# A change to a kernel

A Trainium2 kernel in Tile. Each change is traced through the code before it is run; then its result is given, and at the end why.

## The inputs

From the reference program:

~~~python
D_MODEL = 1024
BATCH = 1
SEQ = 2048
DEPTH = 1
D_CONV = 1024
CONV_WIDTH = 31
RWKV_HEAD = 64
RWKV_HEADS = D_MODEL // RWKV_HEAD
D_RWKV = RWKV_HEADS * RWKV_HEAD
DECAY_LORA = 64
AAA_LORA = 64
TS_WIDTH = 3 * D_RWKV + DECAY_LORA + AAA_LORA
SPLITS = (D_CONV, 2 * D_CONV, 3 * D_CONV, 3 * D_CONV + TS_WIDTH, 3 * D_CONV + TS_WIDTH + D_RWKV, 3 * D_CONV + TS_WIDTH + D_RWKV + D_MODEL)
D_IN = 3 * D_CONV + TS_WIDTH + D_RWKV + 2 * D_MODEL
RWKV_SPLITS = (D_RWKV, 2 * D_RWKV, 3 * D_RWKV, 3 * D_RWKV + DECAY_LORA)
RMS_EPS = 1e-6
LN_EPS = 1e-5
GN_EPS = 64e-5
L2_EPS = 1e-12
kernel_name = 'hybrid_conformer_conv_rwkv7_adaln'
_drawn_inputs = setup_inputs
def setup_inputs(seed: int = 0) -> dict:
    key = jax.random.key(seed)
    ks = jax.random.split(key, 24)
    f32 = jnp.float32
    nrm = lambda k, shape, s: jax.random.normal(k, shape, f32) * s
    L = DEPTH
    return {
        'x': nrm(ks[0], (BATCH, SEQ, D_MODEL), 1.0),
        'c': nrm(ks[1], (BATCH, D_MODEL), 1.0),
        'ada_w': nrm(ks[2], (L, D_MODEL, 3 * D_MODEL), 0.5 * D_MODEL ** -0.5),
        'ada_b': nrm(ks[3], (L, 3 * D_MODEL), 0.01),
        'norm_g': 1.0 + nrm(ks[4], (L, D_MODEL), 0.1),
        'w_in': nrm(ks[5], (L, D_MODEL, D_IN), D_MODEL ** -0.5),
        'conv_k': nrm(ks[6], (L, CONV_WIDTH, D_CONV), CONV_WIDTH ** -0.5),
        'conv_b': nrm(ks[7], (L, D_CONV), 0.01),
        'conv_ln_g': 1.0 + nrm(ks[8], (L, D_CONV), 0.1),
        'conv_ln_b': nrm(ks[9], (L, D_CONV), 0.01),
        'w_conv_out': nrm(ks[10], (L, D_CONV, D_MODEL), D_CONV ** -0.5),
        'rwkv_mu': jax.random.uniform(ks[11], (L, TS_WIDTH), f32, 0.0, 1.0),
        'rwkv_w0': jax.random.uniform(ks[12], (L, D_RWKV), f32, -6.0, -1.0),
        'rwkv_w2': nrm(ks[13], (L, DECAY_LORA, D_RWKV), 0.1 * DECAY_LORA ** -0.5),
        'rwkv_a0': nrm(ks[14], (L, D_RWKV), 0.1),
        'rwkv_a2': nrm(ks[15], (L, AAA_LORA, D_RWKV), 0.5 * AAA_LORA ** -0.5),
        'rwkv_k_k': 0.85 + nrm(ks[16], (L, D_RWKV), 0.05),
        'rwkv_k_a': 1.0 + nrm(ks[17], (L, D_RWKV), 0.05),
        'rwkv_r_k': nrm(ks[18], (L, RWKV_HEADS, RWKV_HEAD), 0.1),
        'rwkv_gn_g': 1.0 + nrm(ks[19], (L, D_RWKV), 0.1),
        'rwkv_gn_b': nrm(ks[20], (L, D_RWKV), 0.01),
        'w_rwkv_out': nrm(ks[21], (L, D_RWKV, D_MODEL), D_RWKV ** -0.5),
        'w_out': nrm(ks[22], (L, D_MODEL, D_MODEL), D_MODEL ** -0.5),
        'final_g': 1.0 + nrm(ks[23], (D_MODEL,), 0.1),
    }
def setup_inputs(seed=0):
    import zlib
    import numpy as np
    out = dict(_drawn_inputs(seed))
    spreads = {}
    factors = {'ada_b': 8.0,
     'conv_b': 8.0,
     'conv_ln_g': 7.354,
     'conv_ln_b': 64.0,
     'rwkv_w2': 8.0,
     'rwkv_a0': 8.0,
     'rwkv_k_k': 5.188,
     'rwkv_k_a': 5.671,
     'rwkv_gn_g': 5.049,
     'rwkv_gn_b': 64.0}
    for name, (base, spread) in spreads.items():
        noise = np.random.default_rng([zlib.crc32(name.encode()), seed]).standard_normal(out[name].shape)
        drawn = base * np.exp(spread * noise) if base else spread * noise
        out[name] = __import__('jax').numpy.asarray(drawn.astype(out[name].dtype))
    for name, factor in factors.items():
        out[name] = (out[name] * factor).astype(out[name].dtype)
    return out
~~~

## The kernel

This version passes the check below. Parts that the changes do not touch are left out, as marked.

~~~python
import math
from contextlib import ExitStack
import concourse.bass as bass
import concourse.tile as tile
from concourse import mybir
from concourse.masks import make_identity
from concourse._compat import with_exitstack
F32 = mybir.dt.float32
F32R = mybir.dt.float32r
I32 = mybir.dt.int32
AF = mybir.ActivationFunctionType
ALU = mybir.AluOpType
AX = mybir.AxisListType
PSUM = bass.MemoryType.PSUM
DRAM = bass.MemoryType.DRAM
P = 128
D = 1024
KT = D // P
TB = 512
NTT = TB // P
CH = 64
NCH = TB // CH
CONVW = 31
HALO = CONVW - 1
DECAY = 0.5 * math.exp(-0.5)
RMS_EPS, LN_EPS, GN_EPS, L2_EPS = 1e-6, 1e-5, 64e-5, 1e-12
BKB, T2B, OCB = 1, 2, 2
KRB, TKB, ASB = 4, 3, 4
HP = 3000
WDVE, WSH = 6, 0
W2 = 4
HB = 8
HXB = 6
PXB, PAB = 1, 3
VVT, SHT, RKT, RHT, YT = "r", "sh", "k", "sh", "M"
ORD = (0, 0, 1, 0, 1, 1)
OE, LE, CE = 0, 0, 1
WLL = 1
TRE = 1
MS, MS2 = 2, 1
WB, WSB = 6, 2
OPAD, MOFF = 64, 16
KEPT = ("in",)
def lplan(t):
    n = {"c": 0, "g": 0}
    r = []
    for part in t.split():
        l = []
        for w in part:
            if w != "-":
                l.append(("1234" if w == "g" else w, n[w]))
                n[w] += 1
        r.append(l)
    return r
G4 = "1234"
FIRST = (("1", 0), ("2", 0), ("3", 0), ("4", 0), ("c", 0), ("c", 1), (G4, 1))
NEXT = (("c", 0), ("1342", 0), ("c", 1), ("1342", 1))
FILL0 = (0, 1, 0, 0, 0, 0)
LP = "cgcg cgcg cgcg cc gg"
XN = ((0,), (1,), (2, 3), ())
ZN = ((0, 1, 2), (3, 4, 5), (6, 7), ())
LSQ, LKR, LA2, LVV, LTK, LUV = 6.0, 6.0, 2.4, 4.0, 2.4, 1.5
LCH, LNORM, LXN, LLOW = 3.4, 30.0, 12.0, 8.0
LLD, LST, LDA, LLA, LPO, LDT, LAS, LT1 = 8.0, 3.0, 4.0, 5.0, 36.0, 5.0, 6.0, 3.0
LOOK, DUO, NHF, LHF, LYJ = 13, 2, 9, 5.0, 34.0
LOOK3, LSD = 80, 2.6
NPB = 4
HPP, HPC, HPX = 4000, 8000, 6000
T_VAL, T_GATE, T_COG, T_R, T_K, T_V, T_LORA, T_ROG, T_GC, T_GR = 0, 8, 16, 24, 32, 40, 48, 49, 57, 65
VECS = [("c", 8), ("ada_b", 24), ("norm_g", 8), ("conv_b", 8), ("conv_ln_g", 8), ("conv_ln_b", 8),
# ... lines 71 to 76 left out
NV = _o
@with_exitstack
def hybrid_block(ctx: ExitStack, tc: tile.TileContext, x, vecs, convk, w2a2, final_g, ada, w_in, w_co, w_ro, w_o, crow, out,
                 seq=2048, groups=(0, 1, 2, 3), phase2=True, dbg=None):
    nc = tc.nc
    NB = seq // TB
    dbg = dbg or {}
    EN = ENT = {0: nc.gpsimd, 1: nc.vector}
    cst = ctx.enter_context(tc.tile_pool(name="cst", bufs=1))
    whl = ctx.enter_context(tc.tile_pool(name="whl", bufs=2))
    dp = ctx.enter_context(tc.tile_pool(name="dp", bufs=1, space=DRAM))
    xT_dram = [dp.tile([P, KT, TB], F32, name=f"xT{b}", tag=f"xT{b}") for b in range(NB)]
    def scratch(n):
        return [[dp.tile([P, TB], F32, name=f"{n}{b}_{j}", tag=f"{n}{b}_{j}") for j in range(KT)] for b in range(NB)]
    o_dram, bv_dram, ro_dram, y_dram, co_dram, gc_dram, gr_dram = [
        scratch(n) for n in ("o_d", "bv_d", "ro_d", "y_d", "co_d", "gc_d", "gr_d")]
    z_dram, u_dram = [[[dp.tile([P, TB], F32, name=f"{n}{b}_{j}", tag=f"{n}{b}_{j}") for j in range(KT)] for b in range(NPB)]
                      for n in ("z_d", "u_d")]
    grow_d = dp.tile([D], F32, name="grow_d", tag="grow_d")
    srow_d = dp.tile([D], F32, name="srow_d", tag="srow_d")
    ident = cst.tile([P, P], F32, name="ident")
    make_identity(nc, ident)
    v = cst.tile([P, NV], F32, name="v")
    def vc(name, j=None):
        o, w = VOFF[name]
        return v[:, o:o + w] if j is None else v[:, o + j:o + j + 1]
    g_col = cst.tile([P, KT], F32, name="g_col")
    g32 = cst.tile([P, 2, 32], F32, name="g32")
    nc.vector.memset(g32, 0.0)
    hgate_col = g32[:, 0, 0:KT]
    ghalf = cst.tile([P, 2, KT], F32, name="ghalf")
    shift_col = cst.tile([P, KT], F32, name="shift_col")
    ones = cst.tile([P, P], F32, name="ones")
    nc.vector.memset(ones, 1.0 / D)
    def rsqrt(y, x_, pool, eng, t=None):
        if t is None:
            t = pool.tile(list(x_.shape), F32, name="rs_t", tag="rs_t")
        eng.tensor_scalar(out=y.bitcast(I32), in0=x_.bitcast(I32), scalar1=-0.5, scalar2=float(0x5F3759DF),
                          op0=ALU.mult, op1=ALU.add)
        for _ in range(3):
            eng.tensor_tensor(out=t, in0=y, in1=y, op=ALU.mult)
            eng.scalar_tensor_tensor(out=t, in0=t, scalar=-0.5, in1=x_, op0=ALU.mult, op1=ALU.mult)
            eng.scalar_tensor_tensor(out=y, in0=t, scalar=1.5, in1=y, op0=ALU.add, op1=ALU.mult)
    def flat(ap):
        return ap.rearrange("p a b -> p (a b)")
    clock, bank, done, grp, blk = [0.0], [0.0], set(), {}, {}
    def te(us):
        clock[0] += us
        return nc.tensor
    threads, lastpe, starts, look = [], [None], [], [LOOK]
    def behind(i):
        tc.add_manual_dep(i.ins, lastpe[0].name,
                          mybir.DependencyInfo(mybir.DependencyClass.NoSync, mybir.DependencyReason.DATA), reason="order")
    class Thread:
        def __init__(self, gen, rank, hp):
            self.gen, self.rank, self.hp, self.cond, self.delay, self.since = gen, rank, hp, None, 0.0, clock[0]
            threads.append(self)
        def ready(self):
            if self.since is None:
                if not self.cond():
                    return False
                self.since = clock[0]
            return clock[0] >= self.since + self.delay
        def resume(self):
            with tc.high_priority(self.hp):
                r = next(self.gen, None)
            if r is None:
                threads.remove(self)
                return
            self.cond, self.delay = r if isinstance(r, tuple) else (None, r)
            self.since = clock[0] if self.cond is None else None
    def pick(jobs):
        for n, j_ in enumerate(jobs[:look[0]]):
            if j_[2] and (n or not (j_[0] is None or j_[0]())):
                if j_[2] > 1:
                    return None
            elif j_[0] is None or j_[0]():
                return j_
        return None
# ... lines 156 to 174 left out
    def mark(fn, hard=1, gate=None):
        def gen():
            fn()
            return
            yield
        return [gate, gen(), hard]
    def duo(a, b):
        ga, gb = a[1], b[1]
        for _ in range(DUO):
            next(ga)
            yield 1
        ra = rb = 1
        while ra or rb:
            if rb:
                rb = next(gb, None)
                if rb:
                    yield 1
            if ra:
                ra = next(ga, None)
                if ra:
                    yield 1
    wcount = [0]
    wsrc = {"in": w_in, "co": w_co, "ro": w_ro, "o": {(cb, kh): w_o[cb, kh] for cb in range(4) for kh in range(2)}}
    msplit = [MS]
    kept = {}
    later = [(cb, kh) for cb in range(4) for kh in range(2)]
    def ogate(n, half):
        back = kept.setdefault(("o", n), [dp.tile([P, KT, P], F32R, name=f"k{p_}_o{n[0]}_{n[1]}", tag=f"k{p_}_o{n[0]}_{n[1]}")
                                          for p_ in "hl"])
        hs = slice(half * 4, half * 4 + 4)
        st, gr, hi = hx("w_st"), hx("w_gr"), hx("w_hi")
        behind(nc.sync.dma_start(st.rearrange("p (k n) -> p k n", k=4), wsrc["o"][n][:, hs, :]))
        behind(nc.sync.dma_start(gr[:, :256], grow_d[n[0] * 256:n[0] * 256 + 256].unsqueeze(0).broadcast_to([P, 256])))
        yield LLD
        s4 = st.rearrange("p (k n) -> p k n", n=256)
        behind(nc.gpsimd.tensor_tensor(out=s4, in0=s4, in1=gr[:, :256].unsqueeze(1).broadcast_to([P, 2, 256]), op=ALU.mult))
        yield LST
        behind(nc.scalar.copy(hi.bitcast(F32R), st))
        yield 1.0
        behind(nc.gpsimd.tensor_tensor(out=st.bitcast(F32R), in0=st, in1=hi, op=ALU.subtract))
        yield LST
        for d_, s_ in zip(back, (hi, st)):
            behind(nc.sync.dma_start(d_[:, hs, :].bitcast(F32), s_.rearrange("p (k n) -> p k n", k=4)))
    ada_ld, front_ld = [None], []
    def load_w(name, n, hl=None, held=None):
        if hl is None:
            hl = [whl.tile([P, KT, P], F32R, name=n_, tag="w", bufs=WB) for n_ in ("w_hi", "w_lo")]
        hi, lo = hl
        back = kept.get((name, n))
        if back is not None:
            nc.sync.dma_start(hi.bitcast(F32), back[0].bitcast(F32))
            nc.sync.dma_start(lo.bitcast(F32), back[1].bitcast(F32))
            return hi, lo
        wcount[0] -= 1
        lo_eng = nc.vector if wcount[0] >= 0 or name != "in" else nc.gpsimd
        for half in range(2):
            hs = slice(half * 4, half * 4 + 4)
            st = whl.tile([P, KT // 2, P], F32, name="w_st", tag="ws", bufs=WSB)
            ada_ld[0] = nc.sync.dma_start(st, wsrc[name][n][:, hs, :]).ins
            with tc.high_priority(HP):
                nc.scalar.copy(hi[:, hs, :], st)
                lo_eng.tensor_tensor(out=lo[:, hs, :], in0=st, in1=hi[:, hs, :].bitcast(F32), op=ALU.subtract)
        if name in KEPT:
            i = "_".join(str(k) for k in (n if isinstance(n, tuple) else (n,)))
            def store():
                kept[(name, n)] = [dp.tile([P, KT, P], F32R, name=f"k{p_}_{name}{i}", tag=f"k{p_}_{name}{i}") for p_ in "hl"]
                nc.sync.dma_start(kept[(name, n)][0].bitcast(F32), hi.bitcast(F32))
                nc.sync.dma_start(kept[(name, n)][1].bitcast(F32), lo.bitcast(F32))
            if held is None:
                store()
            else:
                held.append(store)
        return hi, lo
    def mm3k(ps, w, a, k):
        (whi, wlo), (ahi, alo) = w, a
        ms = msplit[0]
        NS = TB // ms
        for t, (ww, aa) in enumerate(((whi, ahi), (whi, alo), (wlo, ahi))):
            for q in range(ms):
                qs = slice(q * NS, q * NS + NS)
                lastpe[0] = te(0.113 * 2 / ms).matmul(ps[:, qs], ww[:, k, :], aa[k][:, qs], start=(k == 0 and t == 0 and q == 0),
                                 stop=(k == KT - 1 and t == 2 and q == ms - 1), skip_group_check=ms > 1).ins
    def mm3(ps, w, a):
        for k in range(KT):
            mm3k(ps, w, a, k)
    def swish_y(yj, th, j):
        nc.scalar.activation(th, yj, AF.Tanh, scale=hlg[:, j:j + 1], bias=hlb[:, j:j + 1])
        nc.scalar.activation(yj, yj, AF.Identity, scale=vc("conv_ln_g", j), bias=vc("conv_ln_b", j))
        nc.vector.scalar_tensor_tensor(out=yj, in0=th, scalar=1.0, in1=yj, op0=ALU.add, op1=ALU.mult)
    def ada_cols(srow, pool, tag, bufs, pairs):
        for n, (rows, dsts) in enumerate(pairs):
            if n % 2 == 0:
                both = pool.tile([P, 4, D], F32, name="ada_st", tag=tag, bufs=bufs)
            st = both[:, 2 * (n % 2):2 * (n % 2) + 2, :]
            for m in range(2):
                ada_ld[0] = nc.sync.dma_start(st[:, m, :], ada[rows[m]]).ins
                nc.vector.scalar_tensor_tensor(out=st[:, m, :], in0=st[:, m, :], scalar=1.0, in1=srow, op0=ALU.mult,
                                               op1=ALU.mult, accum_out=dsts[m])
            yield
    def silu_row(srow, tmp):
        nc.sync.dma_start(srow, crow.unsqueeze(0).broadcast_to([P, D]))
        nc.scalar.activation(tmp, srow, AF.Tanh, scale=0.5)
        nc.vector.tensor_scalar(out=tmp, in0=tmp, scalar1=0.5, scalar2=0.5, op0=ALU.mult, op1=ALU.add)
        nc.vector.tensor_tensor(out=srow, in0=srow, in1=tmp, op=ALU.mult)
    def xload0():
        xs = []
        for i in range(NTT // 2):
            xt = l3.tile([P, 2, D], F32, name="x0", tag="uv", bufs=2)
            for m in range(2):
                t0 = (2 * i + m) * P
                nc.sync.dma_start(xt[:, m, :], x[t0:t0 + P, :])
                xs.append(xt[:, m, :])
        return xs
    late, early = ExitStack(), ExitStack()
    pm = ctx.enter_context(tc.tile_pool(name="pm", bufs=2, space=PSUM))
    c1 = late.enter_context(tc.tile_pool(name="c1", bufs=1))
    l3 = late.enter_context(tc.tile_pool(name="l3", bufs=3))
    lt = late.enter_context(tc.tile_pool(name="lt", bufs=2))
    pl = late.enter_context(tc.tile_pool(name="pl", bufs=1, space=PSUM))
    px = late.enter_context(tc.tile_pool(name="px", bufs=PXB, space=PSUM))
    pc = late.enter_context(tc.tile_pool(name="pc", bufs=1, space=PSUM))
    e1 = early.enter_context(tc.tile_pool(name="e1", bufs=1, side="right"))
    xp = early.enter_context(tc.tile_pool(name="xp", bufs=HXB, side="right"))
    hp = early.enter_context(tc.tile_pool(name="hp", bufs=1, side="right"))
    e2 = early.enter_context(tc.tile_pool(name="e2", bufs=2, side="right"))
    pa = late.enter_context(tc.tile_pool(name="pa", bufs=PAB, space=PSUM))
    srow = l3.tile([P, D], F32, name="srow", tag="KR", bufs=KRB)
    stmp = l3.tile([P, D], F32, name="stmp", tag="KR", bufs=KRB)
# ... lines 303 to 306 left out
    hlg = cst.tile([P, KT], F32, name="hlg")
    hlb = cst.tile([P, 32], F32, name="hlb")[:, :KT]
    nc.vector.tensor_scalar(out=hlg, in0=vc("conv_ln_g"), scalar1=0.5, scalar2=None, op0=ALU.mult)
    nc.vector.tensor_scalar(out=hlb, in0=vc("conv_ln_b"), scalar1=0.5, scalar2=None, op0=ALU.mult)
    bones = c1.tile([P, P], F32R, name="bones")
    bf = lt.tile([P, P], F32, name="bf", tag="X", bufs=1)
# ... lines 313 to 316 left out
    wlo = c1.tile([P, 2, P], F32R, name="wlo")
    for i in range(2):
        nc.vector.tensor_scalar(out=wlo[:, i, :], in0=ident, scalar1=0.0, scalar2=None, op0=ALU.mult)
    def headsum(ps, full, hi):
        lo = e1.tile([P, TB], F32R, name="s_lo", tag="sq")
        nc.gpsimd.tensor_tensor(out=lo, in0=full, in1=hi.bitcast(F32), op=ALU.subtract)
        nc.tensor.matmul(ps, bones, hi, start=True, stop=False)
        nc.tensor.matmul(ps, bones, lo, start=False, stop=True)
    hones = bones.bitcast(F32)[:, 0::64]
    keepm = c1.tile([P, TB // 2], mybir.dt.bfloat16, name="keepm")
    nc.vector.memset(keepm, 1.0)
    nc.vector.memset(keepm[:, 0::CH], 0.0)
    maskA = c1.tile([P, 4, CH], F32, name="maskA")
    m64 = lt.tile([64, 2, CH], F32, name="m64", tag="X", bufs=1)
# ... lines 331 to 337 left out
    def dcol(name, src, s1, s2):
        t_ = c1.tile([P, VOFF[src][1]], F32, name=name)
        nc.vector.tensor_scalar(out=t_, in0=vc(src), scalar1=s1, scalar2=s2, op0=ALU.mult, op1=ALU.add)
        return t_
# ... lines 342 to 350 left out
    ck = c1.tile([P, KT, CONVW], F32, name="ck")
    tail = c1.tile([P, KT, HALO], F32, name="tail")
    nc.vector.memset(tail, 0.0)
    carry = [c1.tile([P, 25], F32, name=f"carry{i}") for i in range(2)]
    nc.vector.memset(carry[0], 0.0)
    S = []
    for g in range(4):
        s_ = c1.tile([P, 2, P], F32, name=f"S{g}")
        nc.vector.memset(s_, 0.0)
        S.append(s_)
    def hx(name):
        return xp.tile([P, TB], F32, name=name, tag="hx")
    def xnorm(b, tts, wait):
        yield wait
        for tt in tts:
# ... lines 366 to 368 left out
            ss = e2.tile([P, 8], F32, name="ss")
# ... lines 370 to 381 left out
            for kh in range(2):
# ... lines 383 to 386 left out
                pt = pl.tile([P, 4, P], F32, name="late", tag="late")
# ... lines 388 to 400 left out
    def hsplit(h, k, src):
        hi = hp.tile([P, TB], F32R, name="h_hi", tag="h_hi", bufs=HB)
        lo = hp.tile([P, TB], F32R, name="h_lo", tag="h_lo", bufs=HB)
        with tc.high_priority(HP):
            nc.scalar.copy(hi, src)
            nc.vector.tensor_tensor(out=lo, in0=src, in1=hi.bitcast(F32), op=ALU.subtract)
        h[0].append(hi)
        h[1].append(lo)
    def hprep(b, h):
# ... lines 410 to 416 left out
        for k in range(KT):
            hf.append(hx("hf") if b <= NB else
                      e2.tile([P, TB], F32, name="hf", tag="yj", bufs=1) if k % 2 else
                      e2.tile([P, HALO + TB], F32, name="hf", tag="u")[:, :TB])
# ... lines 421 to 425 left out
    def hprep0(xs, ada_steps):
        ss = e2.tile([P, 5, NTT], F32, name="ss0", tag="ss0", bufs=1)
# ... lines 428 to 435 left out
        dg = e2.tile([P, NTT, P], F32, name="dg", tag="yj", bufs=1)
# ... lines 437 to 440 left out
        wf_, held, first = {}, [], (0, 2, 4, 5)
        for k in range(KT):
# ... lines 443 to 447 left out
            pt = (pl, pc)[k % 2].tile([P, NTT, P], F32, name="ps_x", tag=("late", "acc")[k % 2])
# ... lines 449 to 454 left out
            for i, ti in enumerate(tiles_):
                if k == first[i]:
                    hl = None
                    if i >= 2:
                        hl = [l3.tile([P, KT, P], F32R, name="w_f", tag="tk", bufs=TKB) for _ in range(4 - i)]
                        if i == 3:
                            hl.append(lt.tile([P, KT, P], F32R, name="w_f", tag="La", bufs=1))
# ... lines 462 to 464 left out
                    front[ti] = fp_.tile([P, TB], F32, name="ps_f", tag=ft_)
# ... lines 466 to 469 left out
        for ti in tiles_:
# ... lines 471 to 478 left out
    def shifted(b, ps, mi, dst):
        t1 = e2.tile([P, TB], F32, name="t1", tag="t2", bufs=T2B)
        nc.scalar.activation(t1, ps, AF.Identity, scale=mu1[:, mi:mi + 1])
        mu = vc("rwkv_mu", mi)
        nc.vector.scalar_tensor_tensor(out=dst[:, 1:], in0=ps[:, 0:TB - 1], scalar=mu, in1=t1[:, 1:],
                                       op0=ALU.mult, op1=ALU.add)
        nc.scalar.activation(dst[:, 0:1], ps[:, 0:1], AF.Identity, scale=mu1[:, mi:mi + 1], bias=carry[b % 2][:, mi:mi + 1])
        if b + 1 < NB:
            nc.scalar.activation(carry[1 - b % 2][:, mi:mi + 1], ps[:, TB - 1:TB], AF.Identity, scale=mu)
    def ch3(ap):
        return ap.rearrange("p (c t) -> p c t", t=CH)
    def outer(t_):
        return t_.rearrange("p c (f t) -> p c f t", t=CH)[:, :, 0::3, :]
    def inner(t_):
        return t_[:, :, CH:3 * CH]
    def prow(e):
        return slice(64, 128) if e == 0 else slice(0, 64)
    def vrow(e):
        return slice(0, 64) if e == 0 else slice(64, 128)
    kcol, rcol = prow, vrow
    def pair(b, G, q_, pr, uv, Asb, rn, res, flags):
        lora = blk["lora"]
        wf = e1.tile([P, 2, P], F32, name="wf", tag="wf")
# ... lines 502 to 507 left out
        wl = e1.tile([P, 2, P], F32R, name="wl", tag="wl", bufs=WLL)
# ... lines 509 to 513 left out
        pw = pa.tile([P, TB], F32, name="aux", tag="aux")
        te(0.227).matmul(pw, wl[:, 0, :], lora[0], start=True, stop=False)
        te(0.227).matmul(pw, wlo[:, 0, :], lora[0], start=False, stop=True)
        M = e1.tile([P, TB], F32, name="M", tag="M")
        nc.scalar.activation(M, pw, AF.Tanh, scale=0.5, bias=w0h[:, pr:pr + 1])
        pq = pa.tile([P, TB], F32, name="aux", tag="aux")
        te(0.227).matmul(pq, wl[:, 1, :], lora[1], start=True, stop=False)
        te(0.227).matmul(pq, wlo[:, 1, :], lora[1], start=False, stop=True)
        ta = e1.tile([P, TB], F32, name="ta", tag="ta", bufs=1)
        nc.scalar.activation(ta, pq, AF.Tanh, scale=0.5, bias=a0h[:, pr:pr + 1])
        nc.scalar.activation(M, M, AF.Identity, scale=1.0, bias=1.0)
        for half in range(2):
            cs = slice(half * TB // 2, (half + 1) * TB // 2)
            nc.vector.tensor_tensor_scan(out=M[:, cs], data0=keepm, data1=M[:, cs], initial=0.0, op0=ALU.mult, op1=ALU.add)
        E1 = e1.tile([P, NCH, CH + 1], F32, name="E1", tag="E1", bufs=1)
        nc.gpsimd.memset(E1[:, :, 0:1], 1.0)
        nc.scalar.activation(E1[:, :, 1:], ch3(M), AF.Exp, scale=-DECAY)
        E2 = e1.tile([P, TB], F32, name="E2", tag="E2")
        nc.scalar.activation(E2, M, AF.Exp, scale=DECAY)
        pe = l3.tile([P, NCH], F32, name="pe", tag="pe", bufs=4)
# ... lines 534 to 536 left out
        KR = l3.tile([P, NCH // 2, 4 * CH], F32, name="KR", tag="KR", bufs=KRB)
        BK = l3.tile([P, NCH // 2, 4 * CH], F32, name="BK", tag="BK", bufs=BKB)
        k = e1.tile([P, TB], F32, name="k", tag="k")
# ... lines 540 to 548 left out
        sq = e1.tile([P, TB], F32, name="sq", tag="sq")
        nc.scalar.activation(sq, k, AF.Square, scale=vc("rwkv_k_k", pr))
        y = e1.tile([P, TB], F32, name="y", tag=YT)
# ... lines 552 to 560 left out
        pss = pa.tile([P, NCH // 2, 2], F32, name="aux", tag="aux")
# ... lines 562 to 568 left out
        r = e1.tile([P, TB], F32, name="r", tag="r")
# ... lines 570 to 573 left out
        rk = e1.tile([P, TB], F32, name="rk", tag=RKT)
        nc.vector.scalar_tensor_tensor(out=rk, in0=r, scalar=hrk[:, pr:pr + 1], in1=ta, op0=ALU.mult, op1=ALU.mult)
        yield (lambda: G < 2 or ("o", G - 2) in done, LKR)
        for c4 in range(NCH // 4):
            if c4:
                yield LA2
            pA = [pa.tile([P, 2, 256], F32, name="aux", tag="aux") for _ in range(2)]
# ... lines 581 to 602 left out
        vv = e1.tile([P, TB], F32, name="vv", tag=VVT)
        shifted(b, res.pop("V"), T_V + pr - T_R, vv)
        rh = e1.tile([P, TB], F32R, name="rh", tag=RHT)
        nc.scalar.copy(rh, rk)
        lo = e1.tile([P, TB], F32R, name="s_lo", tag="sq")
        nc.gpsimd.tensor_tensor(out=lo, in0=rk, in1=rh.bitcast(F32), op=ALU.subtract)
        yield (lambda: G < 2 or ("norm", G - 2) in done, LVV)
        pv = pa.tile([P, 4, P], F32, name="aux", tag="aux")
# ... lines 611 to 614 left out
        pb = pa.tile([P, TB], F32, name="aux", tag="aux")
        te(0.227).matmul(pb, bones, rh, start=True, stop=False)
        te(0.227).matmul(pb, bones, lo, start=False, stop=True)
# ... lines 618 to 622 left out
        tk = l3.tile([P, NCH, P], F32, name="tk", tag="tk", bufs=TKB)
        yield (lambda: not q_ or G < 1 or ("chain", G - 1) in done, LTK)
        for c4 in range(NCH // 4):
            if c4:
                yield LTK
            pt = pa.tile([P, 4, P], F32, name="aux", tag="aux")
# ... lines 629 to 636 left out
    def inverse(G):
        As, rn, uv, R = grp[G]
        dA = dp.tile([2, 2, NCH // 2, 2, 2, 32, 32], F32, name="dA", tag="dA", bufs=2)
        dT = dp.tile([32, 2, 2, NCH // 2, 2, 2, 32], F32, name="dT", tag="dT", bufs=2)
# ... lines 641 to 648 left out
        La = lt.tile([P, 32, 32], F32, name="La", tag="La", bufs=1)
        dAl = dA.rearrange("q h c e k s t -> (q h c e k) s t")
        for half in range(2):
            behind(nc.sync.dma_start(La[64 * half:64 * half + 64], dAl))
        yield LLD
        TT = lt.tile([P, 16, 32], F32, name="TT", tag="TT", bufs=1)
# ... lines 655 to 658 left out
        tmp = lt.tile([P, 16, 32], F32, name="itmp", tag="i2")
# ... lines 660 to 669 left out
        for half in range(2):
# ... lines 671 to 678 left out
        T11 = lt.tile([P, 2, 2, NCH // 2, 32], F32, name="T11", tag="i2")
# ... lines 680 to 686 left out
    def quarters(e):
        p0 = 64 - 64 * e
        return slice(p0, p0 + 32), slice(p0 + 32, p0 + 64)
    heads = [(q, hh) for q in range(2) for hh in range(2)]
    every = [(q, hh, c) for q in range(2) for hh in range(2) for c in range(NCH // 2)]
    def turns(c4):
        return [(4 * c4 + 2 * a + e, q, hh) for a in range(2) for q, hh in heads for e in range(2)]
    def late_free():
        return clock[0] >= bank[0]
    def last(G, a, b):
        return a
    def merge(G):
# ... lines 699 to 702 left out
        Qs = lt.tile([P, 2, 2, NCH // 2, 32], F32, name="Qs", tag="i2")
        pq = pl.tile([P, 2, 2, NCH // 2, 32], F32, name="late", tag="late")
# ... lines 705 to 725 left out
    def group(b, g, G):
# ... lines 727 to 729 left out
        XO = lt.tile([P, NCH, 2, P], F32, name="XO", tag="XO", bufs=1)
        for e in range(2):
            nc.gpsimd.memset(XO[vrow(e), e::2], 0.0)
        for c4 in range(NCH // 4):
            if c4:
                yield LA2
            pv = pa.tile([P, 2, 2, P], F32, name="aux", tag="aux")
# ... lines 737 to 746 left out
        for c in range(NCH):
# ... lines 748 to 750 left out
            Se = lt.tile([P, 2, P], F32, name="Se", tag="Se", bufs=1)
# ... lines 752 to 755 left out
            xo = px.tile([P, 4, P], F32, name="xo", tag="xo")
# ... lines 757 to 776 left out
        O = uv[:, 0:NCH // 2]
        for c4 in range(NCH // 4):
            yield (late_free, 0.0)
            po = pl.tile([P, 2, 2, P], F32, name="late", tag="late")
# ... lines 781 to 792 left out
        st = lt.tile([P, 16], F32, name="gst", tag="gst")
        rs = lt.tile([P, 16], F32, name="grs", tag="grs")
        def r4(a):
            return a.rearrange("p (a b) -> p a b", a=NTT)
        def bc(a):
            return r4(a).unsqueeze(3).broadcast_to([P, NTT, 4, 64])
        nc.vector.tensor_reduce(out=r4(st), in_=O16, axis=AX.X, op=ALU.add)
        nc.vector.tensor_scalar(out=st, in0=st, scalar1=1.0 / 64, scalar2=None, op0=ALU.mult)
        nc.gpsimd.tensor_tensor(out=O16, in0=O16, in1=bc(st), op=ALU.subtract)
        for half in range(2):
            Dm = lt.tile([P, 8, 64], F32, name="Dm", tag="oc", bufs=OCB)
            nc.scalar.activation(Dm.rearrange("p (a b) n -> p a b n", a=2), O16[:, half * 2:half * 2 + 2], AF.Square)
            nc.vector.tensor_reduce(out=st[:, half * 8:half * 8 + 8], in_=Dm, axis=AX.X, op=ALU.add)
        nc.vector.tensor_scalar(out=st, in0=st, scalar1=1.0 / 64, scalar2=GN_EPS, op0=ALU.mult, op1=ALU.add)
        rt = lt.tile([P, 16], F32, name="grt", tag="rs_t")
        nc.vector.tensor_scalar(out=rs.bitcast(I32), in0=st.bitcast(I32), scalar1=-0.5, scalar2=float(0x5F3759DF),
                                op0=ALU.mult, op1=ALU.add)
        for _ in range(3):
            nc.gpsimd.tensor_tensor(out=rt, in0=rs, in1=rs, op=ALU.mult)
            nc.gpsimd.tensor_tensor(out=rt, in0=rt, in1=st, op=ALU.mult)
            nc.gpsimd.tensor_scalar(out=rt, in0=rt, scalar1=-0.5, scalar2=1.5, op0=ALU.mult, op1=ALU.add)
            nc.gpsimd.tensor_tensor(out=rs, in0=rs, in1=rt, op=ALU.mult)
        nc.gpsimd.tensor_tensor(out=O16, in0=O16, in1=bc(rs), op=ALU.mult)
        yield last(G, LNORM, 22.0)
        for q in range(2):
            pr = 2 * g + q
            yield (late_free, 0.0)
            po = pl.tile([P, NTT, P], F32, name="late", tag="late")
# ... lines 821 to 823 left out
            oc = lt.tile([P, TB], F32, name="oc", tag="oc", bufs=OCB)
            nc.scalar.activation(oc, flat(po), AF.Identity, scale=hgg[:, pr:pr + 1], bias=hgb[:, pr:pr + 1])
            yield LST
            behind(nc.sync.dma_start(o_dram[b][pr], oc))
        done.add(("norm", G))
    def project(h, src):
        w = load_w(*src)
        ps = pm.tile([P, TB], F32, name="ps_main", tag="main")
        mm3(ps, w, h)
        return ps
    def product(ti, take, dve=0, name="in"):
        wcount[0] = dve
        w = load_w(name, ti)
        yield 1
        ps = pm.tile([P, TB], F32, name="ps_main", tag="main")
        h = blk["h"]
        for k in range(KT):
            mm3k(ps, w, h, k)
            if k < KT - 1:
                yield 1
        take(ps)
    def silu2(ps, dst):
        th = e2.tile([P, TB], F32, name="th", tag="t2", bufs=T2B)
        with tc.high_priority(HP):
            nc.scalar.activation(th, ps, AF.Tanh, scale=0.5)
            nc.vector.scalar_tensor_tensor(out=th, in0=th, scalar=1.0, in1=ps, op0=ALU.add, op1=ALU.mult)
        nc.sync.dma_start(dst, th)
    def conv(b, j):
        got = {}
        def gate(pgt):
            got["th"] = th = e2.tile([P, TB], F32, name="th", tag="t2", bufs=T2B)
            with tc.high_priority(HP):
                nc.scalar.activation(th, pgt, AF.Tanh, scale=0.5)
        def val(pvl):
            u = e2.tile([P, HALO + TB], F32, name="u", tag="u")
            nc.gpsimd.tensor_copy(u[:, 0:HALO], tail[:, j, :])
            with tc.high_priority(HP):
                nc.vector.scalar_tensor_tensor(out=u[:, HALO:], in0=got["th"], scalar=1.0, in1=pvl, op0=ALU.add, op1=ALU.mult)
            nc.gpsimd.tensor_copy(tail[:, j, :], u[:, TB:])
            yj = e2.tile([P, TB], F32, name="yj", tag="yj", bufs=1)
            acc = pc.tile([P, TB], F32, name="acc", tag="acc")
# ... lines 865 to 869 left out
            def put():
                yield LYJ
                behind(nc.sync.dma_start(y_dram[b][j], yj))
                done.add(("y", b, j))
            Thread(put(), 3, 0)
        return [[None, product(T_GATE + j, gate, dve()), 0], [None, product(T_VAL + j, val, dve()), 0]]
    def gates(b, j, which="1234"):
        jobs = []
        for w in which:
            ti, d_ = {"1": (T_ROG, ro_dram), "2": (T_COG, co_dram), "3": (T_GR, gr_dram), "4": (T_GC, gc_dram)}[w]
            def take(ps, w=w, d_=d_):
                if w in "12":
                    silu2(ps, d_[b][j])
                else:
                    th = e2.tile([P, TB], F32, name="th", tag="t2", bufs=T2B)
                    with tc.high_priority(HP):
                        nc.scalar.activation(th, ps, AF.Tanh, scale=0.5)
                    nc.sync.dma_start(d_[b][j], th)
# ... lines 888 to 890 left out
    def late_side():
        return all(("y", NB - 1, j) in done for j in range(KT))
    def other():
        return nc.vector if late_side() else nc.gpsimd
    def pace(us):
        return 0.7 * us if late_side() else us
    def lnorm_first(pb, part):
        def yload(j):
            yj = hx("lny")
            behind(nc.sync.dma_start(yj, y_dram[pb][j]))
            return yj
# ... lines 902 to 914 left out
        elif part == 1:
            n_ = [yload(0)]
            yield (late_free, 0.0)
            ps = pl.tile([P, TB], F32, name="late", tag="late")
# ... lines 919 to 940 left out
        else:
            qs = ln0["qs"]
            yield (late_free, 0.0)
            ps = pl.tile([P, TB], F32, name="late", tag="late")
# ... lines 945 to 967 left out
    def z_first(pb):
        def load(j):
            if pb + 1 < NPB:
                r = hx("z"), hx("zb"), hx("zr")
            else:
                z4 = l3.tile([P, NCH, 2, P], F32, name="z4", tag="uv", bufs=2).rearrange(
                    "p a q n -> p (a q n)").rearrange("p (a b) -> p a b", b=TB)
                r = z4[:, 0, :], z4[:, 1, :], z4[:, 2, :]
            for t_, d_ in zip(r, (o_dram, bv_dram, ro_dram)):
                behind(nc.sync.dma_start(t_, d_[pb][j]))
            return r
        hold = pb + 1 < NPB
        when = free if hold else always
        yield (when, 1.0)
        n_ = [load(0)]
        yield LLD
        for j in range(KT):
            yield (when, 0.0)
            item(hold)
            z, bt, rt = n_.pop(0)
            if j + 1 < KT:
                n_.append(load(j + 1))
            behind(nc.gpsimd.tensor_tensor(out=z, in0=z, in1=bt, op=ALU.add))
            other().tensor_tensor(out=z, in0=z, in1=rt, op=ALU.mult)
            yield pace(2 * LST)
            behind(nc.sync.dma_start(z_dram[pb][j], z))
            item(-hold)
    def lora_split(b, ps):
# ... lines 996 to 998 left out
        lw = e1.tile([P, TB], F32R, name="lw", tag="lw")
        la = e1.tile([P, TB], F32R, name="la", tag="la")
        lo_, hi_ = slice(0, 64), slice(64, 128)
        parts = ((lw, lo_, hi_), (la, hi_, lo_))
        for dst, sl, _ in parts:
# ... lines 1004 to 1006 left out
        for _, sl, os_ in parts:
            behind(nc.sync.dma_start(lx[os_], ll[sl]))
        yield LLD
        for dst, _, os_ in parts:
# ... lines 1011 to 1015 left out
        for half in range(2):
# ... lines 1017 to 1035 left out
    mod = lt.tile([P, 16], F32, name="mod", tag="rn")
    gb = lt.tile([P, KT], F32, name="gb", tag="rn")
    nc.vector.scalar_tensor_tensor(out=gb, in0=ab[:, 8:16], scalar=1.0, in1=vc("norm_g"), op0=ALU.add, op1=ALU.mult)
    def ada_steps():
        for k, _ in enumerate(ada_cols(srow, l3, "As", 2, [((k, 8 + k), (mod[:, k:k + 1], mod[:, 8 + k:9 + k]))
                                                             for k in range(KT)])):
            ks, gs = slice(k, k + 1), slice(8 + k, 9 + k)
            nc.scalar.activation(shift_col[:, ks], mod[:, ks], AF.Identity, bias=ab[:, ks])
            nc.scalar.activation(g_col[:, ks], mod[:, gs], AF.Identity, scale=vc("norm_g", k), bias=gb[:, ks])
            yield
    def steer(*jobs):
        return [j for l in jobs for j in l]
    nfill = [0]
    def dve():
        nfill[0] += 1
        return 1 if nfill[0] <= 5 else 0
    ctx_pe = tc.manual_schedule(engines={mybir.EngineType.PE})
    def start_block(b):
        blk["next"], blk["to"] = ([], []), b
        Thread(hprep(b, blk["next"]), 2, 0)
    def swap():
        blk["h"] = blk.pop("next")
    def start_group(b, g):
        G = b * len(groups) + g
        if b + 1 < NB:
            if XN[g]:
                Thread(xnorm(b + 1, XN[g], 25.0 if b and not g else 1.0), 2, HPX)
        if b == 1 and g == 0:
            Thread(side(), 3, 0)
    def always():
        return True
    def free():
        return not blk.get("x") and not ("next" in blk and blk["to"] <= NB)
    def item(d):
        blk["s"] = blk.get("s", 0) + d
    def worker(work):
        while work:
            yield (free, 1.0)
            if work:
                item(1)
                yield from work.pop(0)()
                item(-1)
    def zside(pb):
        yield (lambda: ("norm", 4 * pb + 3) in done, 2 * LST)
        yield from z_first(pb)
        done.add(("x", NB + 2 * pb))
    def side():
        for g in groups:
            yield (free, 1.0)
            item(1)
            yield from gate_cols(g)
            item(-1)
        work = [lambda n_=n_, half=half: ogate(n_, half) for n_ in later for half in range(2)]
        other = Thread(worker(work), 3, 0)
        yield 7.0
        yield from worker(work)
        yield (lambda: other not in threads, 1.0)
        for pb in range(NPB):
            if pb + 1 < NPB:
                yield from zside(pb)
            else:
                Thread(zside(pb), 3, 0)
            yield (lambda pb=pb: all(("y", pb, j) in done for j in range(KT)), 2 * LST)
            for i in range(3):
                yield from lnorm_first(pb, i)
            done.add(("x", NB + 2 * pb + 1))
    def start_pairs(b, g):
        G = b * len(groups) + g
        flags = flagd[G]
        def pstart(q):
            yield (lambda: ("lora", b) in done
                   and (("A", 0) in flags if q else G < 1 or ("B", 1) in flagd[G - 1]), (LLOW if not q and g == 0 else 0.0))
            if not q:
                uv = l3.tile([P, NCH, 2, P], F32, name="uv", tag="uv", bufs=2)
                full[G] = l3.tile([P, 2, 2, NCH, P], F32, name="As", tag="As", bufs=2)
                As = [full[G][:, q_] for q_ in range(2)]
                rn = lt.tile([P, 2, NCH // 2, 2], F32, name="rn", tag="rn")
                grp[G] = (As, rn, uv, rdic[G])
            As, rn, uv, R = grp[G]
            yield from pair(b, G, q, 2 * g + q, uv, As[q], rn, R[q], flags)
        for q in range(2):
            Thread(pstart(q), 1, HPP)
        Thread(group(b, g, G), 0, HPC)
        Thread(merge(G), 0, HPC)
    w4 = {}
    mtags = ["M", "ta", "E2", "k", "sq", "r", "sh", "lw"]
    def whole(name):
        return l3.tile([P, 2, 2, NCH, P], F32R, name=name, tag="As", bufs=2).rearrange(
            "p q h c t -> p (q h) (c t)").rearrange("p a (b t) -> p (a b) t", t=TB)
    def rjob(b, n):
        def take(ppr):
            mr0 = w4.setdefault(("mr", b), [])
            mr0.append(e1.tile([P, TB], F32, name="mr0", tag=mtags[n]))
            with tc.high_priority(HP):
                nc.vector.scalar_tensor_tensor(out=mr0[n], in0=w4.pop(("th", n)), scalar=1.0, in1=ppr, op0=ALU.add, op1=ALU.mult)
        def run():
            w4["th", n] = th = e2.tile([P, TB], F32, name="rth0", tag="t2", bufs=T2B)
            nc.sync.dma_start(th, gr_dram[b][n])
            yield from product(n, take, -1000, "ro")
        return [None, run(), 0]
    def cjob(b, n):
        def take(ppc):
            mr0, m0 = w4["mr", b], w4.setdefault(("m", b), ([], []))
            th = w4.pop(("th", n))
            with tc.high_priority(HP):
                nc.vector.scalar_tensor_tensor(out=th, in0=th, scalar=1.0, in1=ppc, op0=ALU.add, op1=ALU.mult)
            nc.vector.scalar_tensor_tensor(out=mr0[n], in0=th, scalar=0.25, in1=mr0[n], op0=ALU.mult, op1=ALU.add)
            if not n:
                w4["hi"] = whole("m_hi0")
                if b:
                    w4["lo"] = whole("m_lo0")
            hi = w4["hi"][:, n, :]
            if b:
                lo = w4["lo"][:, n, :]
            elif n > 5:
                lo = (e1.tile([P, TB], F32R, name="m_lo0", tag="la") if n == 6 else
                      e1.tile([P, NCH, CH + 1], F32R, name="m_lo0", tag="E1", bufs=1).rearrange("p a b -> p (a b)")[:, :TB])
            else:
                if n % 2 == 0:
                    w4["two"] = (l3.tile([P, NCH // 2, 4 * CH], F32R, name="m_lo0", tag="KR", bufs=KRB) if n < 4 else
                                 l3.tile([P, NCH, P], F32R, name="m_lo0", tag="tk", bufs=TKB)).rearrange(
                                     "p a b -> p (a b)").rearrange("p (a b) -> p a b", b=TB)
                lo = w4["two"][:, n % 2, :]
            nc.scalar.copy(hi, mr0[n])
            nc.vector.tensor_tensor(out=lo, in0=mr0[n], in1=hi.bitcast(F32), op=ALU.subtract)
            m0[0].append(hi)
            m0[1].append(lo)
        def run():
            w4["th", n] = th = e2.tile([P, TB], F32, name="cth0", tag="t2", bufs=T2B)
            nc.sync.dma_start(th, gc_dram[b][n])
            yield from product(n, take, -1000, "co")
        return [None, run(), 0]
    def xload(b):
        w4["x", b] = xts0 = []
        for half in range(2):
            for tt in range(NTT):
                if not b:
                    xt = e1.tile([P, TB], F32, name="xt0", tag=mtags[4 * half + tt])
                else:
                    if tt % 2 == 0:
                        x2 = l3.tile([P, NCH // 2, 4 * CH], F32, name="xt0", tag="KR", bufs=KRB).rearrange(
                            "p a b -> p (a b)").rearrange("p (a b) -> p a b", b=TB)
                    xt = x2[:, tt % 2, :]
                nc.sync.dma_start(xt, x[b * TB + tt * P:b * TB + tt * P + P, half * TB:half * TB + TB])
                xts0.append(xt)
        w4["small", b] = e2.tile([P, HALO + TB], F32, name="small0", tag="u")
    def ojob(b, cb):
        m0, xts0 = w4["m", b], w4["x", b]
        ws = [[flat(t_).rearrange("p (k n) -> p k n", n=256) for t_ in load_w("o", (cb, kh))] for kh in range(2)]
        if cb == 3:
            w4["fg"] = flat(whl.tile([P, KT, P], F32, name="fg0", tag="w", bufs=WB))
            nc.sync.dma_start(w4["fg"], final_g.unsqueeze(0).broadcast_to([P, D]))
        yield 1
        pts = [(pa if cb % 2 else pm).tile([P, 2, 256], F32, name="pout0", tag="aux" if cb % 2 else "main") for _ in range(2)]
# ... lines 1190 to 1192 left out
        vs, rs, rt = sm[:, 16:20], sm[:, 20:24], sm[:, 24:28]
        end = b + 1 == NPB and cb == 3
        def addx(tt):
            with tc.high_priority(HP):
                nc.vector.tensor_tensor(out=xt_[tt], in0=pts[tt // 2][:, tt % 2, :], in1=xt_[tt], op=ALU.add)
            sq = e2.tile([P, TB], F32, name="fsq0", tag="t2", bufs=T2B)[:, :256]
            nc.scalar.activation(sq, xt_[tt], AF.Square, accum_out=sq4[:, tt, cb:cb + 1])
        def norm(t0, t1):
            ts_ = slice(t0, t1)
            nc.vector.tensor_reduce(out=vs[:, ts_], in_=sq4[:, ts_], axis=AX.X, op=ALU.add)
            nc.vector.tensor_scalar(out=vs[:, ts_], in0=vs[:, ts_], scalar1=1.0 / D, scalar2=RMS_EPS, op0=ALU.mult, op1=ALU.add)
            rsqrt(rs[:, ts_], vs[:, ts_], None, nc.vector, rt[:, ts_])
            for tt in range(t0, t1):
                for half in range(2):
                    hs = slice(half * TB, half * TB + TB)
                    xt = xts0[4 * half + tt]
                    nc.vector.scalar_tensor_tensor(out=xt, in0=xt, scalar=rs[:, tt:tt + 1], in1=w4["fg"][:, hs],
                                                   op0=ALU.mult, op1=ALU.mult)
                    nc.sync.dma_start(out[b * TB + tt * P:b * TB + tt * P + P, hs], xt)
# ... lines 1212 to 1234 left out
    for b in range(NB):
        for g in groups:
            G = b * len(groups) + g
            flags, R = flagd.setdefault(G, set()), rdic.setdefault(G, [{}, {}])
            def need(ti, what, q, flags=flags, R=R, G=G):
                def take(ps):
                    R[q][what] = ps
                    flags.add((what, q))
                if b == 0 and g == 0 and q == 0:
                    return [mark(lambda: take(front.pop(ti)))]
                before = {"K": "low", "R": "Kd", "V": "Rd"}[what]
                return [[lambda: (before, q) in flags and (what != "K" or ((G < 2 or ("chain", G - 2) in done) and
                                                                           (not q or ("B", 0) in flags))),
                         product(ti, take), 0]]
# ... lines 1249 to 1259 left out
                    def low(ps, b=b):
                        Thread(lora_split(b, ps), 0, HPP).resume()
# ... lines 1262 to 1303 left out
def kernel(**inputs):
# ... lines 1305 to 1308 left out
    def tiles(w):
        n = w.shape[1] // P
        return np.ascontiguousarray(w.reshape(KT, P, n, P).transpose(2, 1, 0, 3))
# ... lines 1312 to 1326 left out
    args = [nc.dram_tensor(n, t.shape, mybir.dt.from_np(t.dtype), kind="ExternalInput").ap() for n, t in arrays.items()]
    out = nc.dram_tensor("out", (2048, D), F32, kind="ExternalOutput").ap()
# ... lines 1329 to 1333 left out
~~~

## The check

Each version is built for the chip and then run in the instruction-level simulator with its race detector on. The run must end, and the outputs must be finite and agree with the reference within bounds. A version can fail by a data race, a semaphore race, a deadlock, NaN or inf, wrong values, a read of memory that it has not written, or a refusal by the build. The simulator fills memory that was never written with NaN and refuses most reads of bytes that still belong to an earlier tile. Tile gives a tile its slot at its first write; tiles of one tag take their slots in the order in which the code first writes them, while other ready work may be reordered; a deadlock over slots is found when the kernel is built.

## Change 1, to the kernel above

~~~diff
--- before.py
+++ after.py
@@ -38,7 +38,7 @@
 WLL = 1
 TRE = 1
 MS, MS2 = 2, 1
-WB, WSB = 6, 2
+WB = 7
 OPAD, MOFF = 64, 16
 KEPT = ("in",)
 def lplan(t):
@@ -229,7 +229,7 @@
         lo_eng = nc.vector if wcount[0] >= 0 or name != "in" else nc.gpsimd
         for half in range(2):
             hs = slice(half * 4, half * 4 + 4)
-            st = whl.tile([P, KT // 2, P], F32, name="w_st", tag="ws", bufs=WSB)
+            st = hx("w_st").rearrange("p (a b) -> p a b", b=P)
             ada_ld[0] = nc.sync.dma_start(st, wsrc[name][n][:, hs, :]).ins
             with tc.high_priority(HP):
                 nc.scalar.copy(hi[:, hs, :], st)
~~~

### Trace

1. The diff, in order.
   - Hunk 1 sets `WB = 7` and drops `WSB`. Tag "w" in `whl` gets seven slots of 4096 bytes per partition.
   - Hunk 2 takes `st` in `load_w` from `hx("w_st")`, which is tag "hx" in `xp` with `HXB = 6` slots of [P, 512]. It views the tile as [P, 4, 128]. Tag "ws" goes away.

2. Does space change? Before: 6 x 4096 + 2 x 2048 = 28672 bytes. After: 7 x 4096 = 28672. `xp` stays at 6 x 2048. The growth is nil, so the space question closes. No printed line still reads `WSB`.

3. Is the view legal? `hx` returns `xp.tile([P, TB], F32, ...)`, 512 columns, and "p (a b) -> p a b" with b=128 gives [P, 4, 128], the shape of `hi[:, hs, :]`. The dtype stays F32, and `nc.sync.dma_start(st, ...)` fills every byte before `nc.scalar.copy` reads it. `ogate` already rearranges such a tile for a DMA.

4. Do name and pool live long enough? `hx` is defined after `load_w` but resolved at the call. `hprep0` is defined after it, and the weight jobs are built later still. `xp` is in `early`, beside `e2`, which `rjob`, `cjob` and `ojob` still use. Nothing printed closes it sooner.

5. Does an odd WB harm the pairs? `load_w` writes hi half 0, then lo half 0, then the second halves. With seven slots, three pairs and one half of a fourth fit. The fourth lo waits for the oldest pair, whose matmuls precede it. `fg0` takes one more slot in the same rotation. This adds room and no new wait.

6. Who shares "hx" now? `hprep` uses it for `hf` when `b <= NB`, `lnorm_first` for `lny`, `z_first` for three tiles per step, and `ogate` for three. Any use in `xnorm` is on omitted lines. When does `load_w` draw one? Only on the path without a `kept` entry: every "in" weight in block 0, and each "ro" or "co" load. Later "in" loads return early from `kept`, and "o" loads do so after `ogate`.

7. "ro"/"co" loads against `z_first`: load(0) holds 3 slots and load(1) makes 6. The add and multiply for j=0 are traced straight after load(1), so bt0 and rt0 free without later PE work; z0 stays until a store placed behind a later matmul. Two slots turn over, enough for the two halves of one weight. `lnorm_first` is partly left out. No cycle is proven here.

8. Block 0 against `hprep(1, ...)`: `start_block(1)` runs `Thread(hprep(b, blk["next"]), 2, 0)`. It loads eight `hf` tiles, the first six able to fill all six "hx" slots. A slot frees only after `hsplit` has copied `hf` into `h_hi` and `h_lo`. These tags have `HB = 8` slots, all held by block 0's h. Slot k frees after the last block-0 product's `mm3k(ps, w, h, k)`.

9. Can a block-0 weight be loaded after those `hf` writes? Then its `st` is a seventh "hx" tile. `st` waits for hf[0]; hf[0] waits for `hsplit` 0; that waits for old h[0]; old h[0] waits for the last product's matmul; that matmul waits for this weight, or for an earlier product needing it, under the manual PE order. The cycle is closed. Separate "ws" slots kept it open before.

10. Is the ordering real? `start_block` calls and part of the body of `hprep` are left out. The printed evidence is `free()`: `not ("next" in blk and blk["to"] <= NB)`. It holds side users that wait on it from `start_block` until `swap` pops "next", exactly for the blocks whose `hf` comes from "hx". Polling jobs need a guard only if PE steps run in that window. `load_w` has no such guard. Whether an uncached load falls inside it in block 0 is not shown outright.

11. Races: Tile orders slot reuse, and `st` has one DMA writer and two readers on traced dependencies. No unwritten byte is read and no value changes.

12. Weighing: space, shape, lifetime and values all hold. The riskiest change is putting the weights' staging into a ring whose holders can wait on matmuls needing those weights. The likeliest outcome is a slot deadlock found at build, around block 0's last products and `hprep(1)`; the unseen call order leaves real room for a pass.

Verdict before the run: it deadlocks (chance of passing: 36 in 100).

### Result

The version deadlocked.

~~~text
DeadlockException: Deadlock detected!
Tile E1_7691 (needed by I-7692, InstMemset from kernel.py::529) is waiting for a slot of tag 'E1' (without tag= or offset=, a tile's tag is its name) of pool 'e1' (bufs=1); all of that tag's slots are held by E1_6618.
Tile wf_8541 (needed by I-8542, InstDMACopy from kernel.py::503) is waiting for a slot of tag 'wf' (without tag= or offset=, a tile's tag is its name) of pool 'e1' (bufs=1); all of that tag's slots are held by wf_7637.
Tile h_hi_6903 (needed by I-6905, InstTensorCopy from kernel.py::405) is waiting for a slot of tag 'h_hi' (without tag= or offset=, a tile's tag is its name) of pool 'hp' (bufs=8); all of that tag's slots are held by h_hi_531, h_hi_559, h_hi_583, h_hi_617, h_hi_659, h_hi_699, h_hi_770, h_hi_841.
Tile u_10084 (needed by I-10085, InstTensorCopy from kernel.py::859) is waiting for a slot of tag 'u' (without tag= or offset=, a tile's tag is its name) of pool 'e2' (bufs=2); all of that tag's slots are held by u_8247, u_8792.
Tile XO_9105 (needed by I-9106, InstMemset from kernel.py::732) is waiting for a slot of tag 'XO' (without tag= or offset=, a tile's tag is its name) of pool 'lt' (bufs=1); all of that tag's slots are held by XO_7179.
Tile w_st_7273 (needed by I-7274, InstDMACopy from kernel.py::233) is waiting for a slot of tag 'hx' of pool 'xp' (bufs=6); all of that tag's slots are held by hf_6840, hf_6907, hf_6979, hf_7077, hf_7171, hf_7259.
Tile TT_10362 (needed by I-10363, InstMemset from kernel.py::656) is waiting for a slot of tag 'TT' (without tag= or offset=, a tile's tag is its name) of pool 'lt' (bufs=1); all of that tag's slots are held by TT_8312.
If the tiles on a line above must be live at the same time, raise bufs= for their tag or give some of them another tag.
  line 1329, in kernel: with tile.TileContext(nc, schedule_with_timeline_sim=True) as tc:
~~~

## Why change 1 failed

Another version passed the same check. Against the failing version (the hunks that bear on the fault; 4 others are left out):

~~~diff
--- before.py
+++ after.py
@@ -215,25 +215,44 @@
         yield LST
         for d_, s_ in zip(back, (hi, st)):
             behind(nc.sync.dma_start(d_[:, hs, :].bitcast(F32), s_.rearrange("p (k n) -> p k n", k=4)))
+    pending = [(name, n) for name in ("ro", "co") for n in range(KT)]
+    def keep(name, n, half):
+        back = kept.setdefault((name, n), [dp.tile([P, KT, P], F32R, name=f"k{p_}_{name}{n}", tag=f"k{p_}_{name}{n}")
+                                           for p_ in "hl"])
+        hs = slice(half * 4, half * 4 + 4)
+        st, hi = hx("w_st"), hx("w_hi")
+        behind(nc.sync.dma_start(st.rearrange("p (k n) -> p k n", k=4), wsrc[name][n][:, hs, :]))
+        yield LLD
+        behind(nc.scalar.copy(hi.bitcast(F32R), st))
+        yield 1.0
+        behind(nc.gpsimd.tensor_tensor(out=st.bitcast(F32R), in0=st, in1=hi, op=ALU.subtract))
+        yield LST
+        for d_, s_ in zip(back, (hi, st)):
+            behind(nc.sync.dma_start(d_[:, hs, :].bitcast(F32), s_.rearrange("p (k n) -> p k n", k=4)))
     ada_ld, front_ld = [None], []
-    def load_w(name, n, hl=None, held=None):
+    def load_w(name, n, hl=None, held=None, raw=False):
         if hl is None:
             hl = [whl.tile([P, KT, P], F32R, name=n_, tag="w", bufs=WB) for n_ in ("w_hi", "w_lo")]
         hi, lo = hl
         back = kept.get((name, n))
+        if raw:
+            st = l3.tile([P, KT, P], F32, name="w_raw", tag="tk", bufs=TKB)
+            nc.sync.dma_start(st, wsrc[name][n])
+            with tc.high_priority(HP):
+                nc.scalar.copy(hi, st)
+                (nc.gpsimd if name == "ro" and n < 2 else nc.vector).tensor_tensor(out=lo, in0=st, in1=hi.bitcast(F32), op=ALU.subtract)
+            return hi, lo
         if back is not None:
             nc.sync.dma_start(hi.bitcast(F32), back[0].bitcast(F32))
             nc.sync.dma_start(lo.bitcast(F32), back[1].bitcast(F32))
             return hi, lo
+        st = whl.tile([P, KT, P], F32, name="w_st", tag="w", bufs=WB)
+        ada_ld[0] = nc.sync.dma_start(st, wsrc[name][n]).ins
         wcount[0] -= 1
-        lo_eng = nc.vector if wcount[0] >= 0 or name != "in" else nc.gpsimd
-        for half in range(2):
-            hs = slice(half * 4, half * 4 + 4)
-            st = hx("w_st").rearrange("p (a b) -> p a b", b=P)
-            ada_ld[0] = nc.sync.dma_start(st, wsrc[name][n][:, hs, :]).ins
-            with tc.high_priority(HP):
-                nc.scalar.copy(hi[:, hs, :], st)
-                lo_eng.tensor_tensor(out=lo[:, hs, :], in0=st, in1=hi[:, hs, :].bitcast(F32), op=ALU.subtract)
+        with tc.high_priority(HP):
+            nc.scalar.copy(hi, st)
+            lo_eng = nc.vector if wcount[0] >= 0 or (wcount[0] < -1000 and wcount[0] % 4 < W2) else nc.gpsimd
+            lo_eng.tensor_tensor(out=lo, in0=st, in1=hi.bitcast(F32), op=ALU.subtract)
         if name in KEPT:
             i = "_".join(str(k) for k in (n if isinstance(n, tuple) else (n,)))
             def store():
~~~

The staging tile of each uncached weight now shares tag "hx" (`HXB = 6`) with the next block's `hf` tiles. The message shows all six slots held by `hf_6840` to `hf_7259`, and `w_st_7273`, needed by the DMA I-7274, waiting for a seventh.

An `hf` slot frees only once `hsplit` has copied it into `h_hi` and `h_lo`. `h_hi_6903`, also listed, waits because all eight `h_hi` slots hold an earlier set, `h_hi_531` to `h_hi_841`. By their low ids these are likely block 0's. That set frees only after block 0's remaining `mm3k(ps, w, h, k)` calls. One of those needs the weight staged in `w_st_7273`, or follows it in PE order, so the circle closes. The rule is in the code and the message: once all of a ring's slots are held, its holders may not all wait for work that needs that ring's next slot. The waits on E1, wf, u, XO and TT likely follow from the stalled products.

In the starting kernel, tag "ws" with its own two slots protected the same load. The repair stages with `st = whl.tile([P, KT, P], F32, name="w_st", tag="w", bufs=WB)` and deletes the `hx("w_st")` view in `load_w`. That removes this edge of the circle, so it is a cure.

On a chip. The build stops while the instructions are being ordered, so no program exists and nothing reaches a chip.

The trace in hindsight. The forecast was right. Step 9 decided it, from the six "hx" slots and eight h slots counted in step 8. Its chain matches the message: `w_st` waits on the `hf` tiles, and `h_hi` waits on eight older ones.

The recount agrees: 6 x 4096 + 2 x 2048 and 7 x 4096 are both 28672, and eight `hf` loads face six slots.

Step 10 rested on left-out lines, the calls of `start_block` and part of the body of `hprep`, and said so. It left open "Whether an uncached load falls inside it in block 0". The message settles that one does: `w_st_7273` comes after six live `hf` tiles. Step 7's `z_first` doubt is not reached by this result. The trace named no second fault.

To carry over. When a staging tile moves into a ring shared with prefetched tiles, check whether the prefetch can fill every slot while its release waits on matmuls that need the staged data. Equal byte totals do not show that merging two tags is safe.
